# A change to a kernel

A Trainium2 kernel in raw Bass. Each change is traced through the code before it is run; then its result is given, and at the end why.

## The inputs

From the reference program:

~~~python
D_MODEL = 2048
BATCH = 1
SEQ = 512
DEPTH = 2
DEC_BATCH = 8
DEC_SEQ = 1
PAST_LEN = 512
PAGE_SIZE = 128
N_A = DEPTH // 2
N_B = DEPTH - N_A
D_POOL = D_MODEL
POOL_WINDOWS = (2, 4, 8, 16)
N_POOL_GROUPS = len(POOL_WINDOWS)
POOL_GROUP = D_POOL // N_POOL_GROUPS
POOL_BUF = max(POOL_WINDOWS) - 1
HEAD_DIM = 128
N_HEADS = D_MODEL // HEAD_DIM
N_KV = 4
GROUP_REP = N_HEADS // N_KV
D_ATT = N_HEADS * HEAD_DIM
D_KV = N_KV * HEAD_DIM
N_BRANCH = 3
CMP_LEN = 32
CMP_STRIDE = 16
SLC_BLOCK = 64
N_SEL = 8
WINDOW = 512
N_BUCKETS = 32
MAX_DISTANCE = 128
Q_BLOCK = 32
RMS_EPS = 1e-6
SCALE = HEAD_DIM ** -0.5
NEG_INF = -1e30
FORCE_SCORE = 1e9
kernel_name = 'yoco_pool_nsa_decode_step'
~~~

The reference program's inputs, by name, type and shape:

~~~text
x_prompt: float32 [1, 512, 2048]
x_sample: float32 [8, 1, 2048]
state_pool: float32 [1, 8, 15, 2048]
cache_k_cmp: float32 [40, 128, 4, 128]
cache_v_cmp: float32 [40, 128, 4, 128]
cache_k_slc: float32 [40, 128, 4, 128]
cache_v_slc: float32 [40, 128, 4, 128]
state_k_win: float32 [8, 512, 4, 128]
state_v_win: float32 [8, 512, 4, 128]
page_table: int32 [8, 4]
c_prompt: float32 [1, 2048]
c_sample: float32 [8, 2048]
g_norm: float32 [2, 2048]
w_ada: float32 [2, 2048, 6144]
b_ada: float32 [2, 6144]
w_in_a: float32 [1, 2048, 4096]
w_grp: float32 [1, 4, 512, 512]
pool_scale: float32 [1, 2048]
w_out_a: float32 [1, 2048, 2048]
g_kv: float32 [2048]
w_kv: float32 [2048, 3072]
pe_k: float32 [32, 128]
w_ck1: float32 [4096, 128]
w_ck2: float32 [128, 128]
pe_v: float32 [32, 128]
w_cv1: float32 [4096, 128]
w_cv2: float32 [128, 128]
rel_bias: float32 [32, 16]
w_in_b: float32 [1, 2048, 8240]
w_out_b: float32 [1, 2048, 2048]
g_final: float32 [2048]
~~~

## The kernel

This version passes the check below. Parts that the changes do not touch are left out, as marked.

~~~python
from contextlib import ExitStack
import numpy as np
import concourse.bass as bass
from concourse import mybir
F32 = mybir.dt.float32
F32R = mybir.dt.float32r
I32 = mybir.dt.int32
ALU = mybir.AluOpType
ACT = mybir.ActivationFunctionType
AX = mybir.AxisListType
P = 128
DM = 2048
KT = DM // P
TP, TS = 512, 8
T = TP + TS
HT = T // 2
NT = TP // P
ML = 48
NC = 9
NH, NKV, REP, HD = 16, 4, 4, 128
NBR = 3
PB = 15
WINDOWS = (2, 4, 8, 16)
NCMP = 31
CL, CS_ = 32, 16
NPG = 4
# ... lines 27 to 68 left out
def wait(eng, sem, value):
    if not (isinstance(value, int) and value <= 0):
        eng.wait_ge(sem, value)
class Own:
    def __init__(self, eng, sem):
        self.eng, self.sem, self.base, self.n = eng, sem, 0, 0
# ... lines 75 to 78 left out
    def turn(self, i, body):
        if isinstance(i, int) and i == 0:
            self.start = self.base + self.n
            self.base, self.n = self.start, 0
            body(i)
            self.per = self.n
            self.base, self.n = self.start + self.per, 0
        else:
            self.base, self.n = self.start + i * self.per, 0
            body(i)
            assert self.n == self.per
    def ended(self, turns):
        self.base, self.n = self.start + turns * self.per, 0
def looped(eng, own, turns, body, head=1, tail=0):
    for i in range(head):
        own.turn(i, body)
    if turns > head + tail:
        with eng.Fori(head, turns - tail) as i:
            own.turn(i, body)
    for i in range(turns - tail, turns):
        own.turn(i, body)
    own.ended(turns)
Q_U, Q_Z, Q_MIX, Q_OA, Q_KV, Q_G, Q_H, Q_OB = 0, 8, 16, 18, 26, 38, 39, 71
D_U, D_Z, D_MIX, D_OA, D_KV, D_G, D_H, D_OB = 0, 8, 16, 24, 32, 44, 45, 77
Q_END = 79
N_SEC, SEC = 6, 32
# ... lines 105 to 122 left out
def build(nc, ins, outs):
    A = ins
    (y_prompt, y_sample, pool_p, k_cmp_p, v_cmp_p, k_slc_p, v_slc_p, k_win_p, v_win_p,
     pool_s, k_cmp_s, v_cmp_s, k_slc_s, v_slc_s, k_win_s, v_win_s) = outs
    with ExitStack() as ctx:
        def sem(name):
            return ctx.enter_context(nc.semaphore(name))
# ... lines 130 to 147 left out
        PTAB = place("page_tab", [1, 32], I32)
# ... lines 149 to 152 left out
        Y = place("y", [P, KT, T])
        x_at = cursor[0]
        X = place("x", [P, KT, T])
# ... lines 156 to 181 left out
        CSILE = [None, place("c_hidden_early1", [P, NKV * NCMP])]
# ... lines 183 to 186 left out
        PGE = [place(f"pages_early{i}", [P, NPG, 512]) for i in range(2)]
        cursor[0] = BASE + 4 * 4096
        RTE = [place(f"rows_T_early{i}", [P, NKV, TP]) for i in range(2)]
        assert cursor[0] == BASE + 8 * 4096
        cursor[0] = y_at
        W1E = [place(f"w_c1_early{i}", [P, CL, P]) for i in range(2)]
        CSILE[0] = place("c_hidden_early0", [P, NKV * NCMP])
# ... lines 194 to 202 left out
        RMS = nc.alloc_sbuf_tensor_at("rms", [P, T], F32, offset=cursor[0] - T * 4)
        c_norm_end = cursor[0]
        RSTD = nc.alloc_sbuf_tensor_at("rstd", [P, T], F32, offset=(END - 2112) // 32 * 32)
# ... lines 206 to 210 left out
        PHI = [place("pooled_hi0", [P, 4, T], F32R)]
# ... lines 212 to 235 left out
        VCS = nc.alloc_sbuf_tensor_at("vc_sample", [NKV * NCMP, TS, P], F32, offset=c_at)
# ... lines 237 to 245 left out
        RT_T = [place(f"rows_T{i}", [P, NKV, TP]) for i in range(2)]
# ... lines 247 to 252 left out
        BH = place("bias_heads", [P, 2, 512])
# ... lines 254 to 257 left out
        QS = place("q_heads", [P, 2, TP])
        BC = place("bias_cmp", [NCMP, 2, TP])
        VCG = place("vc_group", [NCMP, P])
        GT = place("gate_rows", [P, NT, 48])
        assert cursor[0] <= c_norm_end, (cursor[0], c_norm_end)
        cursor[0] = keep_end
# ... lines 264 to 270 stand in the diff
        QPAD = [place(f"q_one_sample{i}", [P, NKV, 32]) for i in range(2)]
        KN = [place(f"k_new{i}", [P, NKV]) for i in range(2)]
        KCB = [place(f"kc_one_sample{i}", [P, NKV * NCMP]) for i in range(2)]
# ... lines 274 to 278 left out
        SD = [place(f"scores_sample{i}", [P, 513]) for i in range(2)]
        SC = place("scores_cmp", [P, NCMP])
# ... lines 281 to 288 left out
        OM = place("o_sample_tmp", [P, NH, TS])
# ... lines 290 to 301 left out
        def bank(name):
            return ctx.enter_context(nc.psum_tensor(name, [P, 512], F32))
        D = [bank(f"acc{i}") for i in range(4)]
        S = [bank(f"work{i}") for i in range(3)]
        O = bank("out_acc")
        g_scr = dram("g_scr", (NH, 2 * GLEN))
        b_scr = dram("b_scr", (NH, P, 512))
        c_scr = dram("c_scr", (NH, NCMP, TP))
        x_scr = dram("x_scr", (P, KT * T))
        vc_scr = dram("vc_scr", (NCMP, NKV * P))
        kcs_scr = dram("kcs_scr", (TS, P, NKV * NCMP))
        vcs_scr = dram("vcs_scr", (TS, NKV * NCMP, P))
        gd_scr = dram("gd_scr", (NBR, P))
# ... lines 315 to 320 left out
        a_used = sem("ada_used")
# ... lines 322 to 324 left out
        w_used = sem("w_used")
        first_done = sem("first_tile_done")
        acc_free = sem("acc_free")
# ... lines 328 to 355 left out
        s_uo = sem("u_rows_out")
        s_ps = sem("prefix_sums")
# ... lines 358 to 364 stand in the diff
        kv_tr = sem("kv_turned")
        tm_ready = sem("token_rows_ready")
# ... lines 367 to 369 left out
        s_cw1 = [sem(f"compress_weights_in{i}") for i in range(2)]
        s_cwp = [sem(f"compress_weights_prompt_in{i}") for i in range(2)]
        s_co = [[sem(f"compressed_out{kv}{i}") for i in range(2)] for kv in range(2)]
        s_cin = [sem(f"compressed_in{kv}") for kv in range(2)]
        s_pt = sem("page_table_in")
# ... lines 375 to 379 left out
        cw1 = sem("hidden_done")
# ... lines 381 to 383 left out
        s_vcp = sem("vc_prompt_out")
# ... lines 385 to 388 left out
        s_gd = sem("gates_sample_out")
        hd_in = sem("head_data_in")
# ... lines 391 to 428 left out
        def flat(ap):
            return ap.rearrange("p a n -> p (a n)")
# ... lines 431 to 438 left out
        def _(sp):
            o = Own(sp, own["pe"])
            def load(q, j, src, n=256):
                wait(sp, lo_ready, 4 * q + j - 3)
                sp.dma_start(RAW[j][:, :, 0:n], src).then_inc(raw_full[j], 16)
# ... lines 444 to 449 left out
            def ada_load(n):
                s, half, k, b, _ = ada_tile_at(n)
                wait(sp, a_used, n + 1 - (RING0 if n < N_FIRST else RING))
                src = A["w_ada"][s // 3][P * k:P * k + P, DM * (s % 3):DM * (s % 3) + DM]
                src = src.rearrange("p (g h n) -> p g h n", g=4, h=2)[:, :, half, :]
                sp.dma_start(ADA[b][:, :, :], src).then_inc(a_full[b], 16)
            def page_loads(pg, i, b, free, value, cache):
                page = [sp.value_load(PTAB[0:1, bass.ds(b * NPG + t, 1)], min_val=0, max_val=cache.shape[0] - 1) for t in range(NPG)]
                wait(sp, free, value)
                for t in range(NPG):
# ... lines 460 to 470 stand in the diff
                ada_load(n)
            page_set(2)
            sp.wait_ge(s_t, 2)
# ... lines 474 to 482 left out
            sp.wait_ge(ctr, 64)
# ... lines 484 to 514 left out
            def state_load(i, b, state):
                src = state.rearrange("b (t p) g d -> b p t (g d)", p=P)
                src = src[bass.ds(b, 1)] if not isinstance(b, int) else src[b:b + 1]
# ... lines 518 to 529 left out
            for br in range(2):
                def vals(i, br=br):
                    for s in range(4):
                        b = 4 * i + s
                        m = 8 * br + b
                        if isinstance(m, int) and m < 4:
                            sp.wait_ge(ctr, 64 + 4 * (13 + m))
                        if br == 0:
                            page_loads(PG, s, b, pv, m - 3, A["cache_v_slc"])
                        else:
                            sp.wait_ge(pv, m - 3)
# ... lines 541 to 543 left out
            for t in range(5):
                for n in (10 + t, 15 + t):
                    sp.wait_ge(yn_ready[n % 2], n // 2 + 1)
                rows = P if t < NT else TS
                dst = y_prompt[0, t * P:(t + 1) * P] if t < NT else y_sample[:, 0]
                sp.dma_start(dst, YN[t][0:rows, :]).then_inc(yn_out, 16)
            sp.wait_ge(yn_out, 80)
        @block.gpsimd
# ... lines 552 to 558 stand in the diff
                                     A["g_final"].rearrange("(o n) -> o n", o=1), A["pool_scale"])):
                pool.dma_start(VEC[KT * v:KT * v + KT, :], src.rearrange("o (k p) -> (o k) p", p=P)).then_inc(s_rows, 16)
            pool.dma_start(BROW[:, :], A["b_ada"].rearrange("l (k p) -> (l k) p", p=P)).then_inc(s_rows, 16)
            for i, n in enumerate("kv"):
                pool.dma_start(W2[i][:, :], A[f"w_c{n}2"]).then_inc(s_cw, 16)
                pool.dma_start(PE_[i][:, :], A[f"pe_{n}"]).then_inc(s_cw, 16)
            pool.dma_start(RELA[0:32, :], A["rel_bias"]).then_inc(s_rel, 16)
            pool.dma_start(ONEH[:, :], A["onehots"]).then_inc(s_rel, 16)
            nc.gpsimd.memset(CTF[:, :, :], 0.0).then_inc(s_cz, 1)
            nc.gpsimd.memset(PEZ[:, :, :, :], 0.0).then_inc(s_cz, 1)
            def x_rows(t):
                if t >= 2:
                    pool.wait_ge(s_t, 2 + 4 * (t - 1))
                src = A["x_prompt"][0][t * P:(t + 1) * P] if t < NT else A["x_sample"].rearrange("b s d -> (b s) d")
                pool.dma_start(XN[t % 2][0:src.shape[0], :], src).then_inc(s_x[t % 2], 16)
            def apply(a):
                l = a
                for k in range(KT):
                    pool.wait_ge(tn_ready, KT * a + k + 1)
                    wait(pool, h_ready, 2 * KT * a + k - 2)
# ... lines 579 to 581 left out
            def compressed_out(n):
                b, kv = divmod(n, 2)
                pool.wait_ge(cout, n + 1)
                if kv == 0:
                    pool.dma_start(kcs_scr[b], KCT[b % 2][:, :]).then_inc(s_co[0][b % 2], 16)
                else:
                    pool.dma_start(vcs_scr[b], VCT[b % 2][:, :]).then_inc(s_co[1][b % 2], 16)
# ... lines 589 to 595 stand in the diff
                    pool.wait_ge(s_te, 2 + 20 + 6)
                    pool.dma_start(g_scr, GROW[:, :]).then_inc(s_gscr, 16)
                compressed_out(n)
            pool.wait_ge(s_gscr, 16)
# ... lines 600 to 606 stand in the diff
            pool.wait_ge(s_ute, 4)
            pool.dma_start(pool_p[0, 0], UT[0:PB, :]).then_inc(s_uo, 16)
            pool.dma_start(pool_s[0][:, PB - 1, :], UT[PB:PB + TS, :]).then_inc(s_uo, 16)
            for i in range(2):
                o(nc.gpsimd.memset(PAD[i][:, 0:16], 0.0))
            for g, w in enumerate(WINDOWS):
                for k in range(4 * g, 4 * g + 4):
# ... lines 614 to 616 left out
                    src, step = 0, 2
                    while step < w:
                        o(nc.gpsimd.tensor_tensor(PAD[1 - src][:, 16:16 + TP], PAD[src][:, 16:16 + TP], PAD[src][:, 16 - step:16 + TP - step], ALU.add))
                        src, step = 1 - src, 2 * step
                    s_ = PAD[src]
                    o(nc.gpsimd.tensor_tensor(s_[:, 16:32], s_[:, 16:32], CON[:, C_CNT + 16 * g:C_CNT + 16 * g + 16], ALU.mult))
                    o(nc.gpsimd.tensor_scalar(s_[:, 32:16 + TP], s_[:, 32:16 + TP], 1.0 / w, None, ALU.mult))
                    last = nc.gpsimd.tensor_tensor(u, s_[:, 16:16 + TP], u, ALU.subtract)
                    if k < 4 * g + 3:
                        o(last)
                last.then_inc(s_pooled, 1)
                pool.wait_ge(s_pooled, g + 1)
# ... lines 629 to 637 stand in the diff
                                   allow_slow_non_contiguous=True).then_inc(s_bds, 16)
            pool.dma_start(c_scr, bass.AP(tensor=g_scr.tensor, offset=GLEN + 481, ap=[[2 * GLEN, NH], [-16, NCMP], [1, TP]])).then_inc(s_bscr, 16)
            pool.dma_start(pool_s[0][:, 0:PB - 1, :], A["state_pool"][0][:, 1:PB, :]).then_inc(s_copy, 16)
            for n in range(NH // 4):
                pool.wait_ge(w_used, 4 * Q_OA + 8 + 4 * n)
                pool.dma_start(b_scr[4 * n:4 * n + 4], bass.AP(tensor=g_scr.tensor, offset=4 * n * 2 * GLEN + P,
                                                               ap=[[2 * GLEN, 4], [-1, P], [1, 512]])).then_inc(s_bscr, 16)
            def kv_rows(i):
                for t in range(5):
                    n = 5 * i + t
# ... lines 648 to 653 stand in the diff
                    pool.dma_start(dst, TM[n % 4][0:rows, :]).then_inc(tm_out[n % 4], 16)
            pool.wait_ge(h_ready, 2 * KT)
            pool.dma_start(x_scr, flat(X[:, :, :])).then_inc(s_xs, 16)
# ... lines 657 to 661 left out
            pool.dma_start(vc_scr, VCP[:, :, :].rearrange("p g d -> p (g d)")).then_inc(s_vcp, 16)
            for kv in range(2):
                for i in range(2):
# ... lines 665 to 683 stand in the diff
                gd = lambda w: w.rearrange("(t p) (g d) -> g p t d", p=P, d=P)
                for br, v in enumerate((kv_out_p[3], kv_out_p[5])):
# ... lines 686 to 697 stand in the diff
                    if u < 2:
                        last = nc.gpsimd.tensor_tensor(
# ... lines 700 to 710 left out
            pool.wait_ge(w_used, 4 * Q_OB)
            nc.gpsimd.memset(PX[:, :], 0.0)
            nc.gpsimd.memset(ZERO[:, :], 0.0).then_inc(s_dm, 1)
            pool.dma_start(GD[:, :], bass.AP(tensor=gd_scr.tensor, offset=0, ap=[[1, P], [P, NBR]]),
                           allow_slow_non_contiguous=True).then_inc(s_bd, 16)
# ... lines 716 to 747 left out
        def _(act):
            o = Own(act, own["act"])
            def hi(q, j):
                act.wait_ge(raw_full[j], 16 * (q + 1))
                wait(act, w_used, 4 * q + j - 1)
                n = P if isinstance(q, int) and q == Q_G else 256
                nc.scalar.activation(HI[j % 2][:, :, 0:n], RAW[j][:, :, 0:n], ACT.Copy).then_inc(hi_ready, 1)
# ... lines 755 to 767 left out
            def rms(r):
                act.wait_ge(stat_done, r + 1)
                bank, to = (S, RMS) if r else (D, RSTD)
# ... lines 771 to 774 left out
            def hidden(n, kv, out, bank=2):
                act.wait_ge(cw1, n + 1)
                wait(act, cw2, n - 1)
                nc.scalar.activation(out[kv][:, :], (S[2] if bank == 2 else D[3])[:, 0:NKV * NCMP], ACT.Silu, bias=PEC[:, kv:kv + 1]).then_inc(csr, 1)
            def pages_out(n, slot, used=None):
                if used is None:
                    wait(act, cw1, n - 1)
                else:
                    act.wait_ge(dsc, used)
                for g in (1, 3):
                    act.wait_ge(ctr, 4 * n + g + 1)
                    if used is None:
                        nc.scalar.activation(RTE[slot][:, g, :].rearrange("p (l n) -> p l n", l=CS_),
                                             S[1][:, :].rearrange("p (n l) -> p l n", l=CS_), ACT.Copy).then_inc(ctre[1], 1)
                    else:
                        nc.scalar.activation(RT_T[slot][:, g, :], S[1][:, :], ACT.Copy).then_inc(ctre[1], 1)
            pages_out(0, 0)
            act.wait_ge(s_rows, 16 * 8)
            nc.scalar.activation(CSIL[:, :], CROW[:, :], ACT.Silu).then_inc(s_csil, 1)
            for n in range(15):
# ... lines 795 to 801 stand in the diff
                    squares(0, i)
                if n == 8:
# ... lines 804 to 808 left out
            def apply(a):
                l = (0, 1, None)[a]
                for k in range(KT + 1):
                    if k < KT:
                        act.wait_ge(tn_ready, KT * a + k + 1)
                        if a == 2:
                            nc.scalar.activation(X[:, k, :], TN[k % 2][:, :], ACT.Copy, scale=vec(3, k)).then_inc(hf_ready, 1)
# ... lines 816 to 818 left out
                        wait(act, h_ready, 2 * KT * a + k - 2)
                        nc.scalar.activation(HF[k % 3][:, 0:TP], TN[k % 2][:, 0:TP], ACT.Identity,
                                             scale=AMOD[:, l, k, 0:1], bias=MODT[:, ML * l + k, 0:1]).then_inc(hf_ready, 1)
                    if k and a < 2:
# ... lines 823 to 833 stand in the diff
                        hidden(17, 1, CSILP, 3)
            def y_rows(k4):
                for n in range(5 * k4, 5 * k4 + 5):
                    if n % 2 == 1:
# ... lines 838 to 840 left out
                        nc.scalar.activation(YN[t][0:rows, 512 * k4:512 * k4 + 512], S[1][0:rows, :], ACT.Copy).then_inc(yn_ready[1], 1)
            act.wait_ge(amod, 1)
            apply(0)
            def dense_tile(q, d, mm):
                if mm == 0:
                    act.wait_ge(first_done, d + 1)
                else:
                    act.wait_ge(w_used, 4 * q + 4)
            def evac(dst, mm):
                for half, h in enumerate(halves(dst)):
                    last = nc.scalar.activation(h, D[2 * mm + half][:, 0:HT], ACT.Copy)
                last.then_inc(acc_free, 1)
            def u_pairs(i):
                for q, j in ahead(Q_U + i):
                    if not (i == 0 and j in (1, 2)):
                        hi(q, j)
                for mm in range(2):
                    dense_tile(Q_U + i, D_U + i, mm)
                    evac(dyn(Y, 2 * i + mm).rearrange("p o t -> p (o t)"), mm)
            for i in range(8):
                u_pairs(i)
# ... lines 862 to 869 stand in the diff
                    for half, h in enumerate(halves(dyn(ZS, 2 * i + mm).rearrange("p o t -> p (o t)"))):
                        last = nc.scalar.activation(h, D[2 * mm + half][:, 0:HT], ACT.Silu)
                    last.then_inc(acc_free, 1)
            for i in range(8):
# ... lines 874 to 888 stand in the diff
                    pooled_hi(n // 2 + 1)
                hi(Q_MIX + (n + 1) // 4, (n + 1) % 4)
                if n:
                    for k in (2 * n - 2, 2 * n - 1):
                        act.wait_ge(acc_free, 2 * D_MIX + k + 1)
                        y_hi(0, k)
            for k in (14, 15):
                act.wait_ge(acc_free, 2 * D_MIX + k + 1)
# ... lines 897 to 972 left out
            def heads(i):
                for s in range(17):
                    if s < 16:
                        hi(Q_H + 4 * i + (s + 1) // 4, (s + 1) % 4)
                    if s >= 3 and s % 4 in (3, 0):
                        mm, blk = (0, s // 4) if s % 4 == 3 else (1, s // 4 - 1)
                        dense_tile(Q_H + 4 * i + blk, D_H + 4 * i + blk, mm)
                        if blk == 0:
# ... lines 981 to 984 left out
                            nc.scalar.activation(to, D[2 * mm + 1][:, TP - HT:HT], ACT.Copy, scale=SCALE).then_inc(acc_free, 1)
                        else:
                            wait(act, o_used, 6 * i)
# ... lines 988 to 990 left out
                            nc.scalar.activation(to, D[2 * mm + 1][:, TP - HT:HT], ACT.Silu).then_inc(acc_free, 1)
# ... lines 992 to 996 left out
            looped(act, o, 8, heads)
            pages_out(16, 0, 1)
            for br in range(2):
                def stage(i, br=br):
# ... lines 1001 to 1008 stand in the diff
                        if br == 0:
                            nc.scalar.activation(KCB[s][:, :], dyn(KCS, b).rearrange("p o n -> p (o n)"), ACT.Copy)
# ... lines 1011 to 1016 stand in the diff
                src = (SC[:, :], SD[0][:, :], SD[1][:, :])[n]
                nc.scalar.activation(src, src, ACT.Exp, bias=SST[:, n:n + 1], accum_out=SST[:, 4 + n:5 + n]).then_inc(sd_exp, 1)
# ... lines 1019 to 1026 left out
        def _(dve):
            o = Own(dve, own["dve"])
            V = nc.vector
            def lo(q, j):
                dve.wait_ge(hi_ready, 4 * q + j + 1)
                n = P if isinstance(q, int) and q == Q_G else 256
                V.tensor_tensor(LO[j % 2][:, :, 0:n], RAW[j][:, :, 0:n], HI[j % 2][:, :, 0:n].bitcast(F32), ALU.subtract).then_inc(lo_ready, 1)
# ... lines 1034 to 1070 left out
            def compress_out(n):
                b, kv = divmod(n, 2)
                dve.wait_ge(cw2, n + 1)
                if n < 16:
                    wait(dve, s_co[kv][b % 2], 16 * (b // 2))
                    if kv == 0:
                        V.tensor_copy(KCT[b % 2][:, :], O[:, 0:NKV * NCMP]).then_inc(cout, 1)
                    else:
                        V.tensor_copy(VCT[b % 2][:, :], O[0:NKV * NCMP, 0:P]).then_inc(cout, 1)
                elif kv == 0:
                    V.tensor_copy(KCP[:, :], O[:, 0:NKV * NCMP]).then_inc(cout, 1)
                else:
                    V.tensor_copy(flat(VCP[:, :, :]), O[0:NCMP, :]).then_inc(cout, 1)
            def pages_out(n, slot, used=None):
                if used is None:
                    wait(dve, cw1, n - 1)
                else:
                    dve.wait_ge(dsc, used)
                for g in (0, 2):
                    dve.wait_ge(ctr, 4 * n + g + 1)
                    if used is None:
                        V.tensor_copy(RTE[slot][:, g, :].rearrange("p (l n) -> p l n", l=CS_),
                                      S[0][:, :].rearrange("p (n l) -> p l n", l=CS_)).then_inc(ctre[0], 1)
                    else:
                        V.tensor_copy(RT_T[slot][:, g, :], S[0][:, :]).then_inc(ctre[0], 1)
# ... lines 1096 to 1101 left out
            for n in range(15):
                pages_out(n + 1, (n + 1) % 2)
                if n == 0:
                    dve.wait_ge(s_pe, 1)
                    V.tensor_copy(PEZ[:, :, :, 0:1].rearrange("p v l o -> p v (l o)"),
                                  O[:, 384:384 + 2 * CL].rearrange("p (v l) -> p v l", v=2)).then_inc(s_pee, 1)
                    dve.wait_ge(s_pe, 2)
# ... lines 1109 to 1115 stand in the diff
                for b in bias_of_set(n):
                    bias_rows(b)
# ... lines 1118 to 1132 left out
            def apply(a):
                for k in range(KT + 2):
                    if k < KT:
                        if a or k >= 2:
                            dve.wait_ge(hf_ready, KT * a + k - 1)
                            if a < 2:
                                wait(dve, hfs_ready, KT * a + k - 1)
                        V.tensor_tensor(TN[k % 2][:, :], X[:, k, :], RSTD[:, :], ALU.mult).then_inc(tn_ready, 1)
                    if a == 2 and k in (7, 11, 15, 17):
                        y_rows({7: 0, 11: 1, 15: 2, 17: 3}[k])
# ... lines 1143 to 1153 stand in the diff
                        for j in range(4):
                            last = V.memset(RAW[j][:, :, 48:P], 0.0)
                        last.then_inc(s_gz, 1)
                    if a == 1 and k == KT + 1:
                        compress_out(16)
# ... lines 1159 to 1187 left out
            last.then_inc(s_pooled_s, 1)
            los_mods(Q_Z, {0: 3, 4: 4})
            def pooled_lo(g):
                dve.wait_ge(s_ph, g + 1)
                V.tensor_tensor(PLO[g % 2][:, :, :], Y[:, 4 * g:4 * g + 4, :], PHI[g % 2][:, :, :].bitcast(F32), ALU.subtract).then_inc(s_pl, 1)
# ... lines 1193 to 1198 stand in the diff
                if n in (2, 4):
                    pooled_lo(n // 2 + 1)
                lo(Q_MIX + (n + 1) // 4, (n + 1) % 4)
                if n == 1:
                    mod_out(5)
                for mm in range(2):
                    if mm == 0:
                        dve.wait_ge(first_done, D_MIX + n + 1)
                    else:
                        dve.wait_ge(w_used, 4 * Q_MIX + n + 1)
# ... lines 1209 to 1212 left out
                    last.then_inc(acc_free, 1)
# ... lines 1214 to 1218 left out
            def resid(l, q0, d0):
                def body(i, last=None):
                    for q, j in ahead(q0 + i):
                        if not (l == 1 and isinstance(i, int) and i == 7 and j == 0):
                            lo(q, j)
                        if j == 2 and not (isinstance(i, int) and i == 0):
# ... lines 1225 to 1232 stand in the diff
                            dve.wait_ge(first_done, d0 + i + 1)
                        else:
                            dve.wait_ge(w_used, 4 * (q0 + i) + 4)
                        x = dyn(X, m).rearrange("p o t -> p (o t)")
# ... lines 1237 to 1239 left out
                        V.scalar_tensor_tensor(out=x[:, HT:TP], in0=b[:, 0:TP - HT], scalar=gate[:, 0:1], in1=x[:, HT:TP], op0=ALU.mult, op1=ALU.add)
                        dve.wait_ge(acc_free, 2 * (d0 + i) + mm - 1)
                        o(V.tensor_tensor(RT[mm][:, :], b[:, TP - HT:HT], gate[:, 1:NC], ALU.mult))
                        V.tensor_tensor(x[:, TP:T], x[:, TP:T], RT[mm][:, :], ALU.add).then_inc(acc_free, 1)
# ... lines 1244 to 1250 stand in the diff
                                       op0=ALU.mult, op1=ALU.subtract).then_inc(h_ready, 1)
            def beside(j):
# ... lines 1253 to 1300 left out
            W_AT = [0, 1, 3, 6]
# ... lines 1302 to 1427 left out
            for br in range(NBR):
                dst = yd if br == 0 else OM[:, :, :]
# ... lines 1430 to 1443 left out
        def _(pe):
            o = Own(pe, own["pe"])
            mm_, tr = nc.tensor.matmul, nc.tensor.transpose
# ... lines 1447 to 1479 left out
            def bias_rows(n):
# ... lines 1481 to 1485 left out
                mm_(D[n % 2][0:NH, 0:w], RELA[:, :], ONEH[:, at:at + w], start=True, stop=True).then_inc(s_t, 1)
            def stat(r):
                pe.wait_ge(sq_used, KT * (r + 1))
# ... lines 1489 to 1501 stand in the diff
                        first = (l % CS_) * (TP // CS_) + l // CS_
                        at = src[:, :, first:first + NCMP]
# ... lines 1504 to 1509 stand in the diff
                wait(pe, cout, n)
                if kv == 0:
                    last = mm_(O[:, 0:NKV * NCMP], W2[0][:, :], hid[0][:, :], start=True, stop=True)
                elif not prompt:
                    last = mm_(O[0:NKV * NCMP, 0:P], hid[1][:, :], W2[1][:, :], start=True, stop=True)
# ... lines 1515 to 1518 left out
            def position_terms():
                pe.wait_ge(s_cw, 16 * 4)
                for kv in range(2):
                    last = tr(O[:, 384 + CL * kv:384 + CL * kv + CL], PE_[kv][:, :], ident[0:CL, 0:CL])
# ... lines 1523 to 1529 stand in the diff
                                   start=(l < 4), stop=(l >= CL - 4), skip_group_check=True)
                last.then_inc(s_pe, 1)
                pe.wait_ge(s_pee, 2)
                for kv in range(2):
                    last = mm_(O[:, 2 * P + kv:2 * P + kv + 1], PER[:, P * kv:P * kv + P], ones[:, 0:1], start=True, stop=True)
                last.then_inc(s_pe, 1)
            pe.wait_ge(s_pg[0], 64)
            turn_pages(0, PGE[0])
# ... lines 1538 to 1548 stand in the diff
                    turn_pages(1, PGE[1])
                    position_terms()
                if n:
                    second(n - 1, (n - 1) % 2, CSILE)
# ... lines 1553 to 1570 left out
            def products(out, slot, kk, mm, hi_src, lo_src, k, first, end, n=P):
                cols_ = slice(mm * P, mm * P + n)
                for part, src in ((HI, hi_src), (HI, lo_src), (LO, hi_src)):
                    for half in range(2):
# ... lines 1575 to 1581 stand in the diff
                for mm in range(2):
                    if j == 0:
                        wait(pe, acc_free, 2 * d + mm - 1)
                    for kk in range(4):
# ... lines 1586 to 1591 stand in the diff
                    for j in range(4):
                        quad(q0 + i, d0 + i, j, ready if isinstance(i, int) and i == 0 else None)
                looped(pe, o, n, body)
            def pairs_mods(q0, d0, n0, ready, turned):
# ... lines 1596 to 1606 left out
            pe.wait_ge(acc_free, 16)
# ... lines 1608 to 1701 left out
            W_AT = [0, 1, 3, 6]
            def turn(i, u):
                n = 6 * i + u
                pe.wait_ge(p_ready, n + 1)
                if u < 2:
                    for t in range(NT):
                        last = tr(S[0][0:NCMP, P * t:P * t + P], PR[:, NCMP * t:NCMP * t + NCMP], ident)
                else:
                    for b, at, j in ((0, 0, 0), (1, 0, 1), (1, 3, 3), (2, 0, 2)):
                        for t in range(j, NT):
                            c = (at + t - j) * P
                            src = (W_AT[t] + j) * P
                            last = tr(S[b][:, c:c + P], PR[:, src:src + P], ident)
                last.then_inc(b_done, 1)
            def values(i, u):
# ... lines 1717 to 1720 left out
                wait(pe, o_used, n)
                if br == 0:
                    last = mm_(O[:, :], VCG[:, :], PT[0:NCMP, 0:512], start=True, stop=True)
                else:
                    for j, at in ((0, 0), (1, 512), (2, 1024), (3, 512 + 384)):
                        last = mm_(O[:, P * j:512], VG[:, br - 1, j, :], PT[:, at:at + 512 - P * j], start=(j == 0), stop=(j == 3),
                                   skip_group_check=True)
# ... lines 1728 to 1740 stand in the diff
                            scores(i, u)
                values(i, 5)
            looped(pe, o, 8, heads)
            pe.wait_ge(s_dm, 1)
            pe.wait_ge(acc_free, 2 * D_OB)
# ... lines 1746 to 1754 left out
            for br in range(2):
                def keys(i, br=br):
                    for s in range(4):
# ... lines 1758 to 1761 left out
                        pe.wait_ge(qp_ready, m + 1)
                        for c in ctre:
# ... lines 1764 to 1775 stand in the diff
                last = mm_(D[b][:, :], ZERO[:, :], Y[:, 0, 0:512], start=False, stop=True, skip_group_check=True)
            last.then_inc(sd_pe, 1)
# ... lines 1778 to 1780 left out
            mm_(S[1][:, 0:9], PTC[:, :], CON[0:NKV * NCMP, C_OVL:C_OVL + 9], start=True, stop=True).then_inc(sd_pe, 1)
# ... lines 1782 to 1784 left out
            mm_(S[2][:, 0:9], CON[:, C_RSUM:C_RSUM + P], IMP[:, :], start=True, stop=True).then_inc(sd_pe, 1)
# ... lines 1786 to 1790 left out
            pe.wait_ge(s_cin[1], 16)
# ... lines 1792 to 1835 left out
def kernel(**inputs):
# ... lines 1837 to 1842 left out
    ins = {n: nc.dram_tensor(f"in_{n}", a.shape, mybir.dt.from_np(a.dtype), kind="ExternalInput").ap() for n, a in arrays.items()}
# ... lines 1844 to 1847 left out
~~~

## The check

Each version is built for the chip and then run in the instruction-level simulator with its race detector on. The run must end, and the outputs must be finite and agree with the reference within bounds. A version can fail by a data race, a semaphore race, a deadlock, NaN or inf, wrong values, a read of memory that it has not written, or a refusal by the build. The simulator fills memory that was never written with NaN and refuses most reads of bytes that still belong to an earlier tile. The race detector takes semaphore waits and drains, with what follows from them, as order. Queue order serves between TensorE's matmuls and transposes, except in the row-tile case below; on another engine it does not order a compute instruction's write after an earlier compute instruction's read, whatever the distance. It also counts as data races, when nothing orders them, two engines on one PSUM bank and 32-partition quadrant, reads included; two matmuls from different row tiles of one tiling mode into one bank and quadrant; and two Pool instructions in which different Q7 cores both read or both write the same 16 partitions, the cores being counted from each operand's start partition. A wait on an engine's compute instruction covers its earlier compute instructions. Most reads of SBUF or PSUM bytes last written under another tensor's name are refused, padding included.

## Change 1, to the kernel above

~~~diff
--- before.py
+++ after.py
@@ -264,7 +264,7 @@
         SZD = place("z_silu_sample", [P, NBR, NH, TS])
         QD = place("q_sample", [P, NH, TS])
         STAT = place("row_stats", [P, 16])
-        GF = nc.alloc_sbuf_tensor_at("gates_T", [48, T], F32, offset=y_at)
+        GF = nc.alloc_sbuf_tensor_at("gates_T", [48, T], F32, offset=y_at + 3 * T * 4)
         assert cursor[0] <= END, cursor[0]
         cursor[0] = h_at
         cursor[0] = h_at
@@ -358,7 +358,7 @@
         s_pooled = sem("pooled_ready")
         s_pooled_s = sem("pooled_samples_ready")
         s_x0 = sem("x_first_out")
-        s_x1 = sem("x_first_back")
+        s_x1 = [sem(f"x_first_back{i}") for i in range(4)]
         s_ph = sem("pooled_hi_ready")
         s_pl = sem("pooled_split")
         kv_copied = sem("kv_tiles_copied")
@@ -460,11 +460,15 @@
                     sp.dma_start(pg[i][:, t, :], cache[bass.ds(page[t], 1)].rearrange("o t g d -> (o t) (g d)")).then_inc(s_pg[i], 16)
             def page_set(n):
                 page_loads(PGE, n % 2, n // 2, ctr, 4 * n - 4, A["cache_" + "kv"[n % 2] + "_cmp"])
-            def w_c1(dst, kv, done):
-                sp.dma_start(dst[kv][:, :, :], A["w_c" + "kv"[kv] + "1"].rearrange("(l p) n -> p l n", p=P)).then_inc(done[kv], 16)
-            w_c1(W1E, 0, s_cw1)
+            def w_c1(dst, kv, done, part=0, parts=1):
+                n = CL // parts
+                src = A["w_c" + "kv"[kv] + "1"].rearrange("(l p) n -> p l n", p=P)
+                sp.dma_start(dst[kv][:, part * n:part * n + n, :], src[:, part * n:part * n + n, :]).then_inc(done[kv], 16)
+            sp.dma_start(PTAB[:, :], A["page_table"].rearrange("b n -> (b n)").rearrange("(o n) -> o n", o=1)).then_inc(s_pt, 16)
+            w_c1(W1E, 0, s_cw1, 0, 2)
             sp.wait_ge(s_pt, 16)
             page_set(0)
+            w_c1(W1E, 0, s_cw1, 1, 2)
             w_c1(W1E, 1, s_cw1)
             page_set(1)
             for n in range(5):
@@ -552,7 +556,6 @@
         def _(pool):
             o = Own(pool, own["pool"])
             pool.dma_start(CON[:, :], A["consts"]).then_inc(s_con, 16)
-            pool.dma_start(PTAB[:, :], A["page_table"].rearrange("b n -> (b n)").rearrange("(o n) -> o n", o=1)).then_inc(s_pt, 16)
             pool.dma_start(CROW[0:1, :], A["c_prompt"]).then_inc(s_rows, 16)
             pool.dma_start(CROW[1:NC, :], A["c_sample"]).then_inc(s_rows, 16)
             for v, src in enumerate((A["g_norm"][0:1], A["g_norm"][1:2], A["g_kv"].rearrange("(o n) -> o n", o=1),
@@ -589,7 +592,7 @@
             pool.wait_ge(ctr, 4)
             x_rows(0)
             x_rows(1)
-            for n in range(14):
+            for n in range(13):
                 if n in (0, 2, 4):
                     x_rows(2 + n // 2)
                 if n == 11:
@@ -600,7 +603,7 @@
             pool.wait_ge(amod, 1)
             apply(0)
             pool.dma_start(x_scr, flat(X[:, :, :])).then_inc(s_x0, 16)
-            for n in range(14, 16):
+            for n in range(13, 16):
                 compressed_out(n)
             pool.wait_ge(s_x0, 16)
             pool.dma_start(SPN[:, :], A["state_pool"][0].rearrange("b t d -> (b t) d")).then_inc(s_sp, 16)
@@ -629,9 +632,9 @@
             pool.wait_ge(s_x0, 16)
             for c in range(4):
                 pool.wait_ge(acc_free, 2 * (D_MIX + 2 * c + 2))
-                pool.dma_start(flat(X[:, 4 * c:4 * c + 4, :]), x_scr[:, 4 * c * T:4 * (c + 1) * T]).then_inc(s_x1, 16)
-            for g in range(NKV):
-                for b in range(TS):
+                pool.dma_start(flat(X[:, 4 * c:4 * c + 4, :]), x_scr[:, 4 * c * T:4 * (c + 1) * T]).then_inc(s_x1[c], 16)
+            def sample_bias(b):
+                for g in range(NKV):
                     r = 32 * g + 4 * b
                     pool.dma_start(bd_scr[r:r + 4, :], g_scr[4 * g:4 * g + 4, 0:513]).then_inc(s_bds, 16)
                     pool.dma_start(bcd_scr[r:r + 4, :], g_scr[4 * g:4 * g + 4, 31:31 + 16 * NCMP:16],
@@ -648,6 +651,8 @@
                     if n < 2 * TS:
                         c, b = divmod(n, TS)
                         pool.dma_start((k_win_s, v_win_s)[c][b, 0:TP - 1], A[("state_k_win", "state_v_win")[c]][b, 1:TP]).then_inc(s_copy, 16)
+                    elif n < 3 * TS:
+                        sample_bias(n - 2 * TS)
                     pool.wait_ge(tm_ready, n + 1)
                     rows = P if t < NT else TS
                     dst = kv_out_p[i][t * P:(t + 1) * P] if t < NT else kv_out_s[i]
@@ -665,19 +670,19 @@
                     pool.wait_ge(s_co[kv][i], 16 * 4)
             pool.dma_start(KCS[:, :, :], kcs_scr.rearrange("b p n -> p b n")).then_inc(s_cin[0], 16)
             pool.wait_ge(h_ready, 3 * KT)
-            pool.dma_start(VCS[:, :, :], vcs_scr.rearrange("b p n -> p b n")).then_inc(s_cin[1], 16)
-            pool.wait_ge(acc_free, 2 * (D_G + 1))
-            for br in range(NBR):
-                for g in range(NKV):
-                    pool.dma_start(bass.AP(tensor=gd_scr.tensor, offset=br * P + g * 32, ap=[[1, REP], [4, TS]]),
-                                   GF[br * NH + g * REP:br * NH + g * REP + REP, TP:T],
-                                   allow_slow_non_contiguous=True).then_inc(s_gd, 16)
-            pool.wait_ge(s_gd, 16 * 12)
             pool.wait_ge(s_xs, 16)
-            pool.wait_ge(s_vcp, 16)
             pool.wait_ge(s_bscr, 16 * (1 + NH // 4))
             for s in range(4):
                 pool.wait_ge(tm_out[s], 16 * len([n for n in range(30) if n % 4 == s]))
+            def gates_out():
+                pool.wait_ge(acc_free, 2 * (D_G + 1))
+                for br in range(NBR):
+                    for g in range(NKV):
+                        pool.dma_start(bass.AP(tensor=gd_scr.tensor, offset=br * P + g * 32, ap=[[1, REP], [4, TS]]),
+                                       GF[br * NH + g * REP:br * NH + g * REP + REP, TP:T],
+                                       allow_slow_non_contiguous=True).then_inc(s_gd, 16)
+                pool.dma_start(VCS[:, :, :], vcs_scr.rearrange("b p n -> p b n")).then_inc(s_cin[1], 16)
+                pool.wait_ge(s_gd, 16 * 12)
             def head_loads(i):
                 wait(pool, c_done, 6 * i)
                 g = i // 2
@@ -686,12 +691,16 @@
                     src = gd(v)
                     src = src[bass.ds(g, 1)] if not isinstance(g, int) else src[g:g + 1]
                     pool.dma_start(VG[:, br, :, :], src.rearrange("o p t d -> (o p) t d")).then_inc(hd_in, 16)
+                h2 = lambda w: (w[bass.ds(i * 2, 2)] if not isinstance(i, int) else w[2 * i:2 * i + 2]).rearrange("h p n -> p h n")
+                pool.dma_start(BH[:, :, :], h2(b_scr)).then_inc(hd_in, 16)
+                pool.dma_start(BC[:, :, :], h2(c_scr)).then_inc(hd_in, 16)
+                if isinstance(i, int) and i == 0:
+                    pool.wait_ge(s_vcp, 16)
                 vs = vc_scr.rearrange("n (g d) -> g n d", d=P)
                 vs = vs[bass.ds(g, 1)] if not isinstance(g, int) else vs[g:g + 1]
                 pool.dma_start(VCG[:, :], vs.rearrange("o n d -> (o n) d")).then_inc(hd_in, 16)
-                h2 = lambda w: (w[bass.ds(i * 2, 2)] if not isinstance(i, int) else w[2 * i:2 * i + 2]).rearrange("h p n -> p h n")
-                pool.dma_start(BH[:, :, :], h2(b_scr)).then_inc(hd_in, 16)
-                pool.dma_start(BC[:, :, :], h2(c_scr)).then_inc(hd_in, 16)
+                if isinstance(i, int) and i == 0:
+                    gates_out()
                 for u in range(6):
                     n = 6 * i + u
                     pool.wait_ge(r_ready, n + 1)
@@ -795,7 +804,8 @@
                 pages_out(n + 1, (n + 1) % 2)
                 if n == 0:
                     act.wait_ge(s_pee, 3)
-                hidden(n, n % 2, CSILE)
+                if n < 14:
+                    hidden(n, n % 2, CSILE)
                 for i in squares_of_set(n):
                     if i == 0:
                         act.wait_ge(s_te, 22)
@@ -823,11 +833,12 @@
                         act.wait_ge(hf_ready, KT * a + k)
                         act.wait_ge(hfs_ready, KT * a + k)
                         nc.scalar.activation(HH[:, k - 1, :], HF[(k - 1) % 3][:, :], ACT.Copy).then_inc(hhi_ready, 1)
-                    if a == 0 and k == 10:
+                    if a == 0 and k == 3:
+                        hidden(14, 0, CSILE)
+                    if a == 0 and k == 8:
                         hidden(15, 1, CSILE, 3)
-                        hi(Q_U, 0)
-                    if a == 0 and k in (12, 15):
-                        hi(Q_U, (k - 9) // 3)
+                    if a == 0 and k in (5, 10, 14):
+                        hi(Q_U, {5: 0, 10: 1, 14: 2}[k])
                     if a == 1 and k == 10:
                         hidden(16, 0, CSILP)
                     if a == 1 and k == KT:
@@ -862,8 +873,16 @@
                 if i % 4 == 3:
                     mod_rows(2 + i // 4)
             act.wait_ge(s_x0, 16)
+            def pooled_hi(g):
+                wait(act, w_used, 4 * Q_MIX + 2 * (g - 1))
+                nc.scalar.activation(PHI[g % 2][:, :, :], Y[:, 4 * g:4 * g + 4, :], ACT.Copy).then_inc(s_ph, 1)
             def z_pairs(i):
                 for q, j in ahead(Q_Z + i):
+                    if q == Q_MIX:
+                        act.wait_ge(s_uo, 32)
+                        act.wait_ge(s_pooled, 4)
+                        act.wait_ge(s_pooled_s, 1)
+                        pooled_hi(0)
                     hi(q, j)
                 for mm in range(2):
                     dense_tile(Q_Z + i, D_Z + i, mm)
@@ -874,15 +893,8 @@
                 z_pairs(i)
                 if i % 4 == 3:
                     mod_rows(4 + i // 4)
-            def pooled_hi(g):
-                wait(act, w_used, 4 * Q_MIX + 2 * (g - 1))
-                nc.scalar.activation(PHI[g % 2][:, :, :], Y[:, 4 * g:4 * g + 4, :], ACT.Copy).then_inc(s_ph, 1)
             def y_hi(n, k):
                 nc.scalar.activation(HH[:, k, :], Y[:, k, :], ACT.Copy).then_inc(ys_hi, 1)
-            act.wait_ge(s_uo, 32)
-            act.wait_ge(s_pooled, 4)
-            act.wait_ge(s_pooled_s, 1)
-            pooled_hi(0)
             pooled_hi(1)
             for n in range(8):
                 if n in (2, 4):
@@ -1001,8 +1013,6 @@
                     for s in range(2):
                         b = 2 * i + s
                         m = 8 * br + b
-                        if m < 15:
-                            pages_out(17 + m, 1 - s, m + 2)
                         act.wait_ge(dsc, m + 1)
                         if br == 0 and isinstance(b, int) and b == 0:
                             act.wait_ge(s_cin[0], 16)
@@ -1011,6 +1021,8 @@
                         kt_ = (KS if br == 0 else KW)
                         kn = kt_[:, :, bass.ds(b + TP, 1)] if not isinstance(b, int) else kt_[:, :, b + TP:b + TP + 1]
                         nc.scalar.activation(KN[s][:, :], kn.rearrange("p g o -> p (g o)"), ACT.Copy).then_inc(kst, 1)
+                        if m < 15:
+                            pages_out(17 + m, 1 - s, m + 2)
                 looped(act, o, 4, stage, 4)
             for n in range(3):
                 act.wait_ge(sd_step, n + 1)
@@ -1109,7 +1121,7 @@
                     V.tensor_copy(PER[:, :], O[:, 0:2 * P]).then_inc(s_pee, 1)
                     dve.wait_ge(s_pe, 3)
                     V.tensor_copy(PEC[:, :], O[:, 2 * P:2 * P + 2]).then_inc(s_pee, 1)
-                if n:
+                if n and n < 14:
                     compress_out(n - 1)
                 for g in rows_of_set(n):
                     x_turned(g)
@@ -1143,11 +1155,15 @@
                     if k >= 2 and a < 2:
                         dve.wait_ge(hhi_ready, 2 * KT * a + k - 1)
                         V.tensor_tensor(HL[:, k - 2, :], HF[(k - 2) % 3][:, :], HH[:, k - 2, :].bitcast(F32), ALU.subtract).then_inc(h_ready, 1)
+                    if a == 0 and k == 3:
+                        compress_out(13)
                     if a == 0 and k == 9:
+                        dve.wait_ge(cw1, 16)
+                    if a == 0 and k in (9, 11, 15):
+                        lo(Q_U, {9: 0, 11: 1, 15: 2}[k])
+                    if a == 0 and k == 10:
                         compress_out(14)
-                    if a == 0 and k in (11, 13, 16):
-                        lo(Q_U, {11: 0, 13: 1, 16: 2}[k])
-                    if a == 0 and k == 14:
+                    if a == 0 and k == KT + 1:
                         compress_out(15)
                     if a == 1 and k == 12:
                         dve.wait_ge(cw1, 17)
@@ -1193,6 +1209,7 @@
             def y_lo(n, k):
                 dve.wait_ge(ys_hi, KT * n + k + 1)
                 V.tensor_tensor(HL[:, k, :], Y[:, k, :], HH[:, k, :].bitcast(F32), ALU.subtract).then_inc(ys, 1)
+            dve.wait_ge(a_used, N_SEC * SEC - 3)
             pooled_lo(0)
             pooled_lo(1)
             for n in range(8):
@@ -1225,8 +1242,8 @@
                             square_sum(l + 1, i - 1)
                         if last is not None:
                             last(j)
-                    if l == 0 and isinstance(i, int) and i == 0:
-                        dve.wait_ge(s_x1, 64)
+                    if l == 0 and i % 2 == 0:
+                        dve.wait_ge(s_x1[i // 2], 16)
                     for mm in range(2):
                         m = 2 * i + mm
                         if mm == 0:
@@ -1244,7 +1261,7 @@
                 return body
             dve.wait_ge(mt_ready, 6)
             turn_a = resid(0, Q_OA, D_OA)
-            looped(dve, o, 7, turn_a, 2)
+            looped(dve, o, 7, turn_a, 7)
             def kv_lo(k):
                 dve.wait_ge(hhi_ready, KT + k + 1)
                 V.scalar_tensor_tensor(out=HL[:, k, :], in0=X[:, k, :], scalar=vec(2, k), in1=HH[:, k, :].bitcast(F32),
@@ -1489,13 +1506,13 @@
                 for half in range(2):
                     last = mm_(((S if r else D)[half])[:, 0:HT], ones, (SUM if r else SUM0)[:, half * HT:(half + 1) * HT], start=True, stop=True)
                 last.then_inc(stat_done, 1)
-            def turn_pages(n, pg):
-                for g in range(NKV):
+            def turn_pages(n, pg, groups=range(NKV)):
+                for g in groups:
                     wait(pe, ctre[g % 2], 2 * n + g // 2)
                     for t in range(NPG):
                         last = tr(S[g % 2][:, P * t:P * t + P], pg[:, t, P * g:P * g + P], ident)
                     last.then_inc(ctr, 1)
-            def hidden(n, kv, src, w1, by_residue=True, bank=2):
+            def hidden(n, kv, src, w1, by_residue=True, bank=2, between=None):
                 wait(pe, csr, n if bank == 2 else n - 1)
                 for l in range(CL):
                     if by_residue:
@@ -1504,6 +1521,8 @@
                     else:
                         at = src[:, :, l:l + CS_ * (NCMP - 1) + 1:CS_]
                     last = mm_((S[2] if bank == 2 else D[3])[:, 0:NKV * NCMP], w1[kv][:, l, :], at, start=(l == 0), stop=(l == CL - 1))
+                    if l == 11 and between is not None:
+                        between()
                 last.then_inc(cw1, 1)
             def second(n, kv, hid, prompt=False):
                 pe.wait_ge(csr, n + 1)
@@ -1523,7 +1542,7 @@
                 last.then_inc(s_pe, 1)
                 pe.wait_ge(s_pee, 1)
                 for kv in range(2):
-                    pe.wait_ge(s_cw1[kv], 16)
+                    pe.wait_ge(s_cw1[kv], 16 if kv else 32)
                     for l in range(CL):
                         c = l % 4
                         last = mm_(O[32 * c:32 * c + 32, P * kv:P * kv + P], PEZ[:, kv, l, :], W1E[kv][:, l, :],
@@ -1538,11 +1557,12 @@
             for n in range(16):
                 if n and n < 15:
                     pe.wait_ge(s_pg[(n + 1) % 2], 64 * ((n + 1) // 2 + 1))
-                    turn_pages(n + 1, PGE[(n + 1) % 2])
+                    turn_pages(n + 1, PGE[(n + 1) % 2], (0, 1))
                 for c in ctre:
                     pe.wait_ge(c, 2 * n + 2)
-                pe.wait_ge(s_cw1[n % 2], 16)
-                hidden(n, n % 2, RTE[n % 2], W1E, True, 2 if n < 15 else 3)
+                pe.wait_ge(s_cw1[n % 2], 16 if n % 2 else 32)
+                hidden(n, n % 2, RTE[n % 2], W1E, True, 2 if n < 15 else 3,
+                       (lambda: turn_pages(n + 1, PGE[(n + 1) % 2], (2, 3))) if n and n < 15 else None)
                 if n == 0:
                     conditions()
                     pe.wait_ge(s_pg[1], 64)
@@ -1575,7 +1595,7 @@
                         last = mm_(out[half][0:n, 0:HT], part[slot][:, kk, cols_], src[:, k, half * HT:(half + 1) * HT],
                                    start=(first and part is HI and src is hi_src), stop=(end and part is LO))
                 return last
-            def quad(q, d, j, ready=None):
+            def quad(q, d, j, ready=None, between=None):
                 pe.wait_ge(lo_ready, 4 * q + j + 1)
                 if ready is not None:
                     pe.wait_ge(ready[0], ready[1] + 4 * (j + 1))
@@ -1586,6 +1606,8 @@
                         last = products(D[2 * mm:2 * mm + 2], j % 2, kk, mm, HH, HL, 4 * j + kk, j == 0 and kk == 0, j == 3 and kk == 3)
                     if mm == 0 and j == 3:
                         last.then_inc(first_done, 1)
+                    if mm == 0 and between is not None:
+                        between()
                 last.then_inc(w_used, 1)
             def pairs(q0, d0, n, ready):
                 def body(i):
@@ -1728,13 +1750,11 @@
                 last.then_inc(c_done, 1)
             def heads(i):
                 for s in range(16):
-                    quad(Q_H + 4 * i + s // 4, D_H + 4 * i + s // 4, s % 4)
+                    u = (s - 5) // 2
+                    quad(Q_H + 4 * i + s // 4, D_H + 4 * i + s // 4, s % 4, None,
+                         (lambda: turn(i, u)) if s >= 5 and s % 2 == 1 else None)
                     if s >= 6 and s % 2 == 0:
                         values(i, (s - 6) // 2)
-                    if s >= 4 and s % 2 == 0:
-                        u = (s - 4) // 2
-                        if u < 6:
-                            turn(i, u)
                     if s >= 3 and s % 2 == 1:
                         u = (s - 3) // 2
                         if u < 6:
@@ -1764,12 +1784,14 @@
                             pe.wait_ge(c, 32 + 2 * m + 2)
                         pe.wait_ge(kst, m + 1)
                         for g in range(NKV):
-                            r = slice(32 * g, 32 * g + 32)
-                            q = QPAD[s % 2][:, g, :]
-                            mm_(D[br][r, :], q, RT_T[s % 2][:, g, :], start=False, stop=False, skip_group_check=True)
-                            last = mm_(D[2][r, br:br + 1], q, KN[s % 2][:, g:g + 1], start=False, stop=False, skip_group_check=True)
-                            if br == 0:
-                                last = mm_(D[3][r, 0:NCMP], q, KCB[s % 2][:, NCMP * g:NCMP * g + NCMP], start=False, stop=False, skip_group_check=True)
+                            mm_(D[br][32 * g:32 * g + 32, :], QPAD[s % 2][:, g, :], RT_T[s % 2][:, g, :], start=False, stop=False, skip_group_check=True)
+                        for g in range(NKV):
+                            last = mm_(D[2][32 * g:32 * g + 32, br:br + 1], QPAD[s % 2][:, g, :], KN[s % 2][:, g:g + 1],
+                                       start=False, stop=False, skip_group_check=True)
+                        if br == 0:
+                            for g in range(NKV):
+                                last = mm_(D[3][32 * g:32 * g + 32, 0:NCMP], QPAD[s % 2][:, g, :], KCB[s % 2][:, NCMP * g:NCMP * g + NCMP],
+                                           start=False, stop=False, skip_group_check=True)
                         last.then_inc(dsc, 1)
                 looped(pe, o, 2, keys, 2)
             for b in range(4):
~~~

### Trace

1. The hunks, in order.
 - `GF` moves from `y_at` to `y_at + 3*T*4`, which is Y slot 3.
 - `s_x1` becomes four semaphores; Pool increments one per X chunk, and DVE waits at even i, with `looped(dve, o, 7, turn_a, 7)`.
 - The SP queue takes the PTAB load, and `W1E[0]` arrives in two halves (`s_cw1[0]` to 32).
 - Pool: compressed_out is split at 13, `sample_bias` moves into kv_rows, and `gates_out` plus the VCS load move into head_loads(0). VCG is loaded after BH and BC.
 - ACT: hidden(14) moves into apply(0), hidden(15) and hi(Q_U, 0..2) move within it, pooled_hi(0) moves into z_pairs, and sample pages_out follows KN.
 - DVE: compress_out(13..15) and lo(Q_U) move, with waits on `cw1` 16 and `a_used` 189.
 - PE: turn_pages is split around hidden, turn sits inside quad, and the sample matmuls are regrouped.

2. GF. Does a head write reach slot 3 before the gate DMAs have read it? Slots 2 and 3 belong to trip i=1. In trip 0 Pool runs `gates_out()`, ending in `pool.wait_ge(s_gd, 16 * 12)`, before its u loop. That loop feeds `p_ready`, which PE's turn awaits in every trip. Trip 1's outputs therefore follow the reads. Twelve DMAs of 16 give 192, all waited for. PE's own GF reads are in left-out lines. The placement fits the later read.

3. X chunks. `s_x1[i // 2]` needs an int i; head=7 makes i=0..6 ints, and l=1 short-circuits. Waits fall at i=0,2,4,6 for chunks 0..3. Trip i touches X slots 2i and 2i+1, so trips 0 and 1 use chunk 0 and trip 6 uses 12 and 13 of chunk 3. Trip 7 uses 14 and 15, after the i=6 wait. Each semaphore gets exactly one 16. For the Own count, trip 1 already satisfied `assert self.n == self.per` as an int, and the printed body has no case for ints 2..6.

4. SP loads. `s_cw1[0]` carries two DMAs in flight, where an intermediate value proves nothing; both waits, in position_terms and before hidden, ask 32 for kv=0 and 16 for kv=1. Halves are l 0..15 and 16..31. PTAB's value_load stands after `sp.wait_ge(s_pt, 16)`. These hold.

5. Split page turns. At n=1 PE turns groups 0 and 1 of set 2, then runs hidden(1) to l=11, then groups 2 and 3. Group 2 waits `ctre[0]` >= 2*2+1 = 5, which DVE's g=0 copy of set 2 gives. That copy waits `cw1` >= 1, hidden(0), already past. ACT's copy of g=1 is the same. Neither waits on hidden(1), so no cycle. The accumulation is in S[2] and transposes go to S[0] and S[1], so no zero region is shared. n=14 turns set 15 this way, n=15 nothing; the lambda runs at once, so its n is right.

6. Tail of the compression. PE's second(14) now waits `csr` 15 and `cout` 14, supplied by ACT and DVE at k=3 of apply(0). Could PE owe apply(0) something placed after second(14)? apply(0) needs RSTD, `amod` and X turned. ACT and DVE consume sets only for n in range(15). PE's lines 1553 to 1570 are left out, so this is not decidable and not counted as a fault.
 From k=3 on: DVE compress_out(13) needs second(13), whose `csr` 14 comes from ACT's n=13. ACT k=8 needs `cw1` 16. DVE k=10 compress_out(14) needs second(14). second(15) then needs csr 16 (ACT k=8) and cout 15 (DVE k=10). DVE k=17 takes compress_out(15). The `s_co` waits ask 48 for n=13, 14, 15, whose sources n <= 11 are issued in Pool's first 13.

7. Early hi and lo. The slots RAW(4), HI(2), LO(2) would fill eight 4096-byte units, matching `BASE + 8 * 4096`; RTE[0] takes the two after the first four, RTE[1] the last two, if the left-out placements follow that order. Is HI[0], written at k=5, still RTE[0] in use? hidden(14) reads RTE[0], and ACT's hidden(14) at k=3 waits `cw1` 15. LO lies over RTE[1], read by hidden(15), and DVE adds `dve.wait_ge(cw1, 16)` before lo. The new waits match that layout.
 hi(Q_U, 2) at ACT k=14 waits `w_used` 1. PE's first U quad needs lo_ready 1 (DVE k=9) and h_ready 4, both earlier. DVE's lo(2) at k=15 follows. A PE wait for cout 16 before U would cycle, but the printed lines contain none.

8. pooled_hi(0) in z_pairs. With i=7 the step (Q_MIX, 0) follows hi(15, 1..3). It waits `w_used` 4*16-2 = 62, two quads into tile 15, whose hi are issued; the lo and loads do not depend on this. `s_pooled_s` is incremented by DVE before los_mods(Q_Z); Pool's s_pooled needs U results. No loop shows. hi(16,0) waits 63, also reachable. Previously s_ph implied mod_rows(5) had passed; the lost order over the ada buffers is replaced for PLO by `dve.wait_ge(a_used, N_SEC * SEC - 3)` = 189. Whether PHI[0] or PLO touches the last three ada tiles depends on left-out placements.

9. Pool moves. sample_bias runs at n=16..23, eight b by four g, two DMAs each: 64 increments as before. g_scr was waited on earlier. In head_loads(0) VG, BH and BC are now written before the D_G and `s_vcp` waits; `h_ready` 3*KT and all `tm_out` still precede them. At 3*KT the apply(1) users of TN and HF are finished. VCP's own place is left out. VCG's source is guarded by `pool.wait_ge(s_vcp, 16)` in trip 0. hd_in still gains five 16s. VCS only loads later, its reader waiting `s_cin[1]`.

10. PE heads. The sequence scores0, turn0, scores1, values0, turn1, scores2 is unchanged. turn0 now follows half of quad 5, which needs lo 5; ACT issues hi(s+1) first at step s, and DVE's heads are left out. Turn falls on odd s, so j=0's acc_free wait is not before it. u is rebound only after the lambda has run.

11. Samples. KN waits dsc m+1; pages_out waits dsc m+2. The old order put m+2 before kst m+1, so dsc starts two ahead, and the new order asks the weaker wait first. PE's regrouped matmuls write the same regions without start; `last` is the final one in either br, covering the rest. No row tiles differ, as all contract 128 partitions.

12. Forecast: no printed line fails. The riskiest new access is hi(Q_U, 0) at k=5 over RTE[0], closed by hidden(14)'s wait `act.wait_ge(cw1, n + 1)`. The residual risks are a cycle at second(14) and a race from the earlier BH or PHI writes, both in left-out lines. A pass is expected.

Verdict before the run: it passes the check (chance of passing: 75 in 100).

### Result

The version passed the check.

## Why change 1 passed

A near version failed with a semaphore race:

~~~text
SemaphoreRace: DVE (I-6210) waits for semaphore $160 x_first_back >= 16, which can be met by Pool (I-3334) (incremented it to 16) and also by Pool (I-3340) (incremented it to 64): on hardware the wait may pass after either.
~~~

From that version to this one:

~~~diff
--- before.py
+++ after.py
@@ -359,5 +359,5 @@
         s_pooled_s = sem("pooled_samples_ready")
         s_x0 = sem("x_first_out")
-        s_x1 = sem("x_first_back")
+        s_x1 = [sem(f"x_first_back{i}") for i in range(4)]
         s_ph = sem("pooled_hi_ready")
         s_pl = sem("pooled_split")
@@ -633,5 +633,5 @@
             for c in range(4):
                 pool.wait_ge(acc_free, 2 * (D_MIX + 2 * c + 2))
-                pool.dma_start(flat(X[:, 4 * c:4 * c + 4, :]), x_scr[:, 4 * c * T:4 * (c + 1) * T]).then_inc(s_x1, 16)
+                pool.dma_start(flat(X[:, 4 * c:4 * c + 4, :]), x_scr[:, 4 * c * T:4 * (c + 1) * T]).then_inc(s_x1[c], 16)
             def sample_bias(b):
                 for g in range(NKV):
@@ -1244,5 +1244,5 @@
                             last(j)
                     if l == 0 and i % 2 == 0:
-                        dve.wait_ge(s_x1, 16 * (i // 2 + 1))
+                        dve.wait_ge(s_x1[i // 2], 16)
                     for mm in range(2):
                         m = 2 * i + mm
~~~

The partial reload of X is where the near version broke. Pool issues four DMAs, paced by `pool.wait_ge(acc_free, 2 * (D_MIX + 2 * c + 2))` (36, 40, 44, 48). That orders their starts, and nothing waits for one to complete before the next.

DVE no longer waits for all of X. With `s_x1[i // 2]` at trips 0, 2, 4 and 6 it waits for one chunk. Trip i touches slots 2i and 2i+1, so each wait comes before the chunk's first use. Each semaphore receives a single increment of 16 from `.then_inc(s_x1[c], 16)`, so reaching 16 means that chunk has landed.

The near version kept one `x_first_back` and waited for `16 * (i // 2 + 1)`: 16, 32, 48, 64. Its message names the wait for 16, met by Pool's increment to 16 and also by the one to 64; that is trip 0. The Trainium skill's page on DMA gives the rule: DMAs in flight on one semaphore can fill each other's count, so an intermediate value does not tell which bytes landed. The old single wait for 64 was safe because it needed all four.

On a chip. No chip run of this version is shown, and a pass in the simulator leaves that open.

The trace in hindsight. The forecast was right. Step 3 decided it: "Each semaphore gets exactly one 16", with the chunks matched to trips 0, 2, 4 and 6. It did not set out why one shared semaphore would fail, though step 4 applied that rule to `s_cw1`. The recounts hold: 192 for `s_gd`, 5 for `ctre[0]`, 48 for `s_co`, 62 and 63 for `w_used`, 64 increments for the sample biases.

Steps 2, 6, 7, 8, 9 and 10 rested partly on left-out lines, and step 7's RAW, HI and LO layout was a guess. The pass settles, for this program in the simulator, the doubts left open over a cycle at second(14) and over earlier writes to BH and PHI.

To carry over. When one wait for a group of DMAs is split into a wait per part, check that each part has its own semaphore, or that each earlier part is awaited before the next is issued; otherwise a partial count on a shared semaphore does not identify which DMA landed.
